# A change to a kernel

A Trainium2 kernel in raw Bass. Each change is traced through the code before it is run; then its result is given, and at the end why.

## The inputs

From the reference program:

~~~python
D_MODEL = 1024
BATCH = 1
SEQ = 256
DEPTH = 2
CONF_WIDTH = 512
CONF_KERNEL = 31
SSM_D_INNER = 1024
SSM_HEADDIM = 64
SSM_HEADS = SSM_D_INNER // SSM_HEADDIM
SSM_GROUPS = 2
SSM_STATE = 128
SSM_CONV = 4
SSM_CHUNK = 128
SSM_XBC = SSM_D_INNER + 2 * SSM_GROUPS * SSM_STATE
ATTN_HEADS = 8
ATTN_HEAD_DIM = 64
ATTN_WIDTH = ATTN_HEADS * ATTN_HEAD_DIM
MOBA_BLOCK = 256
MOBA_TOPK = 3
MOBA_Q_CHUNK = 64
FFN_DENSE = 2816
N_EXPERTS = 8
MOE_TOPK = 2
FFN_EXPERT = 3584
N_BRANCHES = 3
EPS = 1e-6
IN_SPLITS = (2 * CONF_WIDTH, SSM_D_INNER, SSM_XBC, SSM_HEADS, 3 * ATTN_WIDTH, N_BRANCHES * D_MODEL)
IN_WIDTH = 2 * CONF_WIDTH + SSM_D_INNER + SSM_XBC + SSM_HEADS + 3 * ATTN_WIDTH + N_BRANCHES * D_MODEL
kernel_name = 'hybrid_conformer_ssd_moba_moe_block'
~~~

The reference program's inputs, by name, type and shape:

~~~text
x: float32 [1, 256, 1024]
c: float32 [1, 1024]
norm1_w: float32 [2, 1024]
norm2_w: float32 [2, 1024]
ada_w: float32 [2, 1024, 6144]
ada_b: float32 [2, 6144]
w_in: float32 [2, 1024, 8208]
conf_conv_w: float32 [2, 31, 512]
conf_conv_b: float32 [2, 512]
conf_ln_w: float32 [2, 512]
conf_ln_b: float32 [2, 512]
conf_out: float32 [2, 512, 1024]
ssm_conv_w: float32 [2, 4, 1536]
ssm_conv_b: float32 [2, 1536]
ssm_dt_bias: float32 [2, 16]
ssm_A_log: float32 [2, 16]
ssm_D: float32 [2, 16]
ssm_norm_w: float32 [2, 1024]
ssm_out: float32 [2, 1024, 1024]
attn_out: float32 [2, 512, 1024]
mix_out: float32 [2, 1024, 1024]
ffn_w_gate: float32 [1, 1024, 2816]
ffn_w_up: float32 [1, 1024, 2816]
ffn_w_down: float32 [1, 2816, 1024]
moe_router_w: float32 [1, 1024, 8]
moe_router_b: float32 [1, 8]
moe_w_gate: float32 [1, 8, 1024, 3584]
moe_w_up: float32 [1, 8, 1024, 3584]
moe_w_down: float32 [1, 8, 3584, 1024]
final_norm_w: float32 [1024]
~~~

## The kernel

This version passes the check below. Parts that the changes do not touch are left out, as marked.

~~~python
import concourse.bass as bass
from concourse import mybir
from contextlib import ExitStack
P = 128
D_MODEL, SEQ, DEPTH = 1024, 256, 2
KT = D_MODEL // P
TT = SEQ // P
CONF_WIDTH, CONF_TAPS = 512, 31
CT = CONF_WIDTH // P
HEADS_S, GROUPS = 16, 2
DI = 1024
XT = 12
SSM_TAPS = 4
HEADS_A, DH = 8, 64
IN_WIDTH = 8208
DT_COL = 3584
FFN_DENSE, FFN_EXPERT, EXPERTS = 2816, 3584, 8
EPS = 1e-6
NEG = -1e30
PADC = CONF_TAPS - 1
VAL, GLU, Z, XBC, Q, K, V, GATE = 0, 4, 8, 16, 28, 32, 36, 40
W_CHUNKS = 32
LOOPED = 12
ADA_CHUNKS = 24
# ... lines 25 to 30 stand in the diff
GD, GE = FFN_DENSE // 256, FFN_EXPERT // 256
R_N1, R_N2, R_ADA, R_CB, R_LW, R_LB, R_SB, R_SN, R_FN = 0, 8, 16, 64, 68, 72, 76, 88, 96
ROWS = 104
def ring_plan():
    order = []
    for l in range(DEPTH):
        order += [("w", l, n) for n in range(W_CHUNKS)]
        order += [("conf", l, a) for a in range(2)] + [("attn", l, a) for a in range(2)]
        order += [("ssm", l, a) for a in range(4)] + [("mix", l, a) for a in range(4)]
        if l == 0:
            for g in range(GD):
                order += [("g", 0, g), ("u", 0, g)] + ([("d", 0, g - 1)] if g else [])
            order += [("d", 0, GD - 1)]
    plan, last, fills, nxt = {}, {}, [0] * SLOTS, 0
    for key in order:
        if key[0] in "gud":
            slot = {"g": 0, "u": 2, "d": 4}[key[0]] + key[2] % 2
        else:
            slot, nxt = nxt % SLOTS, nxt + 1
        fills[slot] += 1
        plan[key] = (slot, fills[slot], last.get(slot))
        last[slot] = key
    return order, plan, last, fills
def trunk(nc, x, c, norm1_w, norm2_w, ada_w, ada_b, w_in, conf_conv_w, conf_conv_b, conf_ln_w, conf_ln_b, conf_out,
# ... lines 55 to 63 left out
    with ctx:
# ... lines 65 to 69 left out
        proj = sb("proj", [P, 64, SEQ])
# ... lines 71 to 73 left out
        sq = sb("sq", [P, KT, SEQ])
# ... lines 75 to 81 left out
        ident = sb("ident", [P, P])
# ... lines 83 to 90 left out
        ccol = sb("ccol", [P, KT])
# ... lines 92 to 97 left out
        modc = sb("modc", [P, 48])
# ... lines 99 to 109 left out
        ps = ctx.enter_context(nc.psum_tensor("ps", [P, 8, 512], fp32))
        x_in = proj[:, 0:8, :].rearrange("p (t a) n -> p t (a n)", t=TT)
        xs_tm = proj[:, XBC:XBC + 8, :].rearrange("p (t a) n -> p t (a n)", t=TT)
        prev = proj[:, XBC + 8:XBC + 12, :].rearrange("p (g a) n -> p g (a n)", g=GROUPS)
        xdt = proj[:, 0:8, :].rearrange("p (t a) n -> p t (a n)", t=TT)
        xdtd = sq[:, 0:4, :].rearrange("p a n -> p (a n)")
        ao = proj[:, V:V + 4, :]
        ysq = proj[:, Q:Q + 8, :]
        merged = hT
        hm = proj[:, 0:4, :].rearrange("p (b j) n -> p b j n", b=2)
        sil = proj[:, 4:6, :]
        hsm = proj[:, 44:46, 0:P]
        pg_m = proj[:, 6:8, :]
        ysb = proj[:, 8:16, :].rearrange("p (t a) n -> p t (a n)", t=TT)
        xg = proj[:, 16:24, :]
        h_tm = proj[:, 24:32, :].rearrange("p (t a) n -> p t (a n)", t=TT)
        p_m = proj[:, 40:42, :]
        pgT = proj[:, 42:44, :]
        o_tm = proj[:, 48:56, :].rearrange("p (t a) n -> p t (a n)", t=TT)
        csq = cpad[:, :, 0:SEQ]
        crow = b_tm[0:KT, 0, :]
        ada_first = ([aring[:, i, :] for i in range(ADA_SLOTS)]
                     + [proj[:, 8 * i:8 * i + 8, :].rearrange("p a n -> p (a n)") for i in range(1, 5)]
                     + [xc[:, 0:8, :].rearrange("p a n -> p (a n)"), aring[:, 0, :]])
        seg = heads[:, 0:1024].rearrange("p (b r n) -> p b r n", b=2, r=4)
        cdec = heads[:, 1024:1536].rearrange("p (r n) -> p r n", r=4)
        sc = heads[:, 0:768].rearrange("p (b n) -> p b n", b=2)
        pT = heads[:, 768:1536].rearrange("p (b n) -> p b n", b=2)
        aacc = proj[:, GATE:GATE + ADA_CHUNKS, :]
        slot_i = sc[:, 0, 0:SEQ].bitcast(i32)
        prow, cwrow, swrow = (v_tm[:, 0:2, 128 * i:128 * i + 128] for i in range(3))
        dall = v_tm[:, 0:2, 384:384 + HEADS_S]
        rt = cdec[:, :, :].rearrange("p a b -> p (a b)")[:, 0:20 * TT * EXPERTS].rearrange(
            "p (i t e) -> p i t e", t=TT, e=EXPERTS)
        gr = xc[:, 0:6, :].rearrange("p (a b) n -> p a b n", a=3)
        full = [sem(f"ring_full{s}") for s in range(SLOTS)]
        x_in_s = sem("x_loaded")
        par_s = [sem(f"params_loaded{l}") for l in range(DEPTH)]
        cst_s = sem("consts_made")
        pcst = sem("pool_step")
        prow_s = sem("param_rows_transposed")
        pcol_s = sem("param_cols_ready")
        ccol_s = sem("c_act_ready")
        xtr_s = sem("x_transposed")
        x_s = sem("x_ready")
        sq_s = sem("norm_squares")
        st_s = sem("norm_sums")
        var_s = sem("norm_var")
        sd_s = sem("norm_sd")
        nx_s = sem("normed_tiles")
        h_s = sem("h_ready")
        c_in_s = sem("c_loaded")
        ctr_s = sem("c_transposed")
        afirst = [sem(f"ada_first_loaded{i}") for i in range(ADA_FIRST)]
        afull = [sem(f"ada_ring_full{s}") for s in range(ADA_SLOTS)]
        aacc_s = sem("ada_partial_ready")
        apool_s = sem("ada_partial_ready_pool")
        pstep = sem("pool_ada_step")
        atr_s = sem("ada_transposed")
        ared_s = sem("ada_reduced")
# ... lines 170 to 175 left out
        proj_s = sem("proj_mm")
        ev_s = sem("proj_evacuated")
# ... lines 178 to 188 left out
        xv_s = sem("xbc_conv")
# ... lines 190 to 201 left out
        ao_s = sem("attn_ready")
        xst_s = sem("xs_transposed")
        xse_s = sem("xs_tm_ready")
# ... lines 205 to 225 left out
        mg_s = sem("merge_step")
# ... lines 227 to 290 left out
        def _(sp):
# ... lines 292 to 294 left out
            for a in range(ADA_FIRST):
# ... lines 296 to 298 left out
                if a == ADA_FIRST - 1:
# ... lines 300 to 302 left out
            for key in ORDER:
# ... lines 304 to 307 left out
                if kind == "w":
                    src, dst = columns(w_in[l], 256 * a + (HEADS_S if 256 * a >= DT_COL else 0), 256), wide(s)
                elif kind == "conf":
                    src, dst = columns(conf_out[l], 512 * a, 512), half(s)
                elif kind == "attn":
                    src, dst = columns(attn_out[l], 512 * a, 512), half(s)
                elif kind == "ssm":
                    src, dst = columns(ssm_out[l], 256 * a, 256), wide(s)
                elif kind == "mix":
                    src, dst = columns(mix_out[l], 256 * a, 256), wide(s)
                elif kind == "g":
                    src, dst = columns(ffn_w_gate[0], 256 * a, 256), wide(s)
                elif kind == "u":
                    src, dst = columns(ffn_w_up[0], 256 * a, 256), wide(s)
                else:
                    src, dst = ffn_w_down[0][256 * a:256 * a + 256, :].rearrange("(j p) n -> p j n", p=P), rows2(s)
                sp.dma_start(dst, src).then_inc(full[s], 16)
# ... lines 325 to 353 left out
        def _(pool):
            g = nc.gpsimd
            g.memset(ident[:, :], 0.0).then_inc(pcst, 1)
            pool.wait_ge(pcst, 1)
            g.affine_select(out=ident[:, :], in_=ident[:, :], compare_op=ALU.not_equal, fill=1.0, base=0,
# ... lines 359 to 366 left out
                            pattern=[[1, P]], channel_multiplier=-1).then_inc(cst_s, 1)
            for c0 in (0, 256):
                g.affine_select(out=amask[:, c0:c0 + P], in_=amask[:, c0:c0 + P], compare_op=ALU.is_ge, fill=NEG,
                                base=0, pattern=[[-1, P]], channel_multiplier=1).then_inc(cst_s, 1)
            g.tensor_copy(slot_f[:, :], slot_i[:, :]).then_inc(cst_s, 1)
            g.memset(cpad[:, :, :], 0.0).then_inc(cst_s, 1)
            def ada_load(n):
                i = n - ADA_FIRST
                l, a, slot = n // ADA_CHUNKS, n % ADA_CHUNKS, (n + 1) % ADA_SLOTS
                if i < ADA_SLOTS:
                    pool.wait_ge(aacc_s, (2, ADA_FIRST)[i])
                else:
                    pool.wait_ge(apool_s, i - ADA_SLOTS + 1)
                g.dma_start(aring[:, slot, :].rearrange("p (k n) -> p k n", k=KT),
                            ada_w[l][:, 256 * a:256 * a + 256].rearrange("(k p) n -> p k n", p=P)
                            ).then_inc(afull[slot], 16)
            steps = 0
            for n in range(ADA_FIRST, ADA_FIRST + ADA_SLOTS):
                ada_load(n)
# ... lines 386 to 393 stand in the diff
                for half_k in (4, 2, 1):
                    last.then_inc(pstep, 1)
                    steps += 1
                    pool.wait_ge(pstep, steps)
                    dst = w[:, 0:half_k, :] if half_k > 1 else aacc[:, a, :].unsqueeze(1)
                    last = g.tensor_tensor(dst, w[:, 0:half_k, :], w[:, half_k:2 * half_k, :], ALU.add)
                last.then_inc(apool_s, 1)
                if n + ADA_SLOTS < DEPTH * ADA_CHUNKS:
                    ada_load(n + ADA_SLOTS)
        CONSTS = 7
        def param_loads(layer):
            def rows(v):
                return v.rearrange("(m p) -> m p", p=P)
            for l in (layer,):
                for src, r in ((norm1_w[l], R_N1), (norm2_w[l], R_N2), (ada_b[l], R_ADA), (conf_conv_b[l], R_CB),
                               (conf_ln_w[l], R_LW), (conf_ln_b[l], R_LB), (ssm_conv_b[l], R_SB),
                               (ssm_norm_w[l], R_SN), (final_norm_w, R_FN)):
                    v = rows(src)
                    yield prow[r:r + v.shape[0], l, :], v
                yield cwrow[0:CONF_TAPS * CT, l, :], conf_conv_w[l].rearrange("k (m p) -> (k m) p", p=P)
                yield swrow[0:SSM_TAPS * XT, l, :], ssm_conv_w[l].rearrange("k (m p) -> (k m) p", p=P)
            for l in (layer,):
                yield wdt[:, l, :, :], w_in[l][:, DT_COL:DT_COL + HEADS_S].rearrange("(k p) n -> p k n", p=P)
                yield dtb[:, l, :], ssm_dt_bias[l:l + 1, :].broadcast_to([P, HEADS_S])
                yield alog[:, l, :], ssm_A_log[l:l + 1, :].broadcast_to([P, HEADS_S])
                yield dall[:, l, :], ssm_D[l:l + 1, :].broadcast_to([P, HEADS_S])
            if layer == 0:
# ... lines 421 to 425 left out
        def _(pe):
# ... lines 427 to 429 left out
            nc.tensor.transpose(ps[:, 7, 0:KT], crow, ident[0:KT, 0:KT]).then_inc(ctr_s, 1)
            pe.wait_ge(x_in_s, 32)
            for m in range(KT):
                for t in range(TT):
                    last = nc.tensor.transpose(ps[:, m // 2, (m % 2) * SEQ + t * P:(m % 2) * SEQ + (t + 1) * P],
                                               x_in[:, t, m * P:(m + 1) * P], ident[:, :])
            last.then_inc(xtr_s, 1)
            pe.wait_ge(cst_s, CONSTS)
            def param_columns(l):
                pe.wait_ge(par_s[l], 16 * N_PARAMS[l])
                nc.tensor.transpose(ps[:, 5 + l, 0:ROWS], prow[0:ROWS, l, :], ident[0:ROWS, 0:ROWS])
                nc.tensor.transpose(ps[:, 5 + l, 128:128 + CONF_TAPS * CT], cwrow[0:CONF_TAPS * CT, l, :],
                                    ident[0:CONF_TAPS * CT, 0:CONF_TAPS * CT])
                nc.tensor.transpose(ps[:, 5 + l, 256:256 + SSM_TAPS * XT], swrow[0:SSM_TAPS * XT, l, :],
                                    ident[0:SSM_TAPS * XT, 0:SSM_TAPS * XT]).then_inc(prow_s, 1)
            def norm_sums(ni):
                for k in range(KT):
                    if k % 2 == 0:
                        pe.wait_ge(sq_s, KT // 2 * ni + k // 2 + 1)
                    last = mm(ps[:, 2, 0:SEQ], ones[:, :], sq[:, k, :], start=(k == 0), stop=(k == KT - 1))
                last.then_inc(st_s, 1)
            def ada_transpose(l, q):
                n = ADA_CHUNKS // 2 * l + q
                if l == 0 and 2 * q < ADA_FIRST:
                    pe.wait_ge(aacc_s, 2 * q + 2)
                else:
                    pe.wait_ge(apool_s, ADA_CHUNKS * l + 2 * q + 2 - ADA_FIRST)
                if n >= 2:
                    pe.wait_ge(ared_s, n - 1)
                for j in range(4):
                    last = nc.tensor.transpose(ps[:, ADA_BANK[l] + q % 2, j * P:(j + 1) * P],
                                               aacc[:, 2 * q + j // 2, (j % 2) * P:(j % 2 + 1) * P], ident[:, :])
                last.then_inc(atr_s, 1)
            def w_chunk(l, n, s, fill):
                pe.wait_ge(full[s], fill)
                for j in range(2):
                    for k in range(KT):
                        last = mm(ps[:, n % 2, j * SEQ:(j + 1) * SEQ], wide(s)[:, k, j * P:(j + 1) * P], hT[:, k, :],
                                  start=(k == 0), stop=(k == KT - 1))
                last.then_inc(proj_s, 1)
            def scores(l, h):
                if h >= 2:
                    pe.wait_ge(msk_s, HEADS_A * l + h - 1)
                p0 = DH * (h % 2)
                q, k = proj[p0:p0 + DH, Q + h // 2, :], proj[p0:p0 + DH, K + h // 2, :]
                mm(ps[:, 3 + h % 2, 0:P], q[:, 0:P], k[:, 0:P], start=True, stop=True)
                mm(ps[:, 3 + h % 2, P:P + SEQ], q[:, P:SEQ], k[:, :], start=True, stop=True).then_inc(sc_s, 1)
            def probs_transpose(l, h):
                pe.wait_ge(pr_s, HEADS_A * l + h + 1)
                for i in range(3):
                    last = nc.tensor.transpose(ps[:, 5 + h % 2, i * P:(i + 1) * P], sc[:, h % 2, (0, 1, 2)[i] * P:
                                               ((0, 1, 2)[i] + 1) * P], ident[:, :])
                last.then_inc(ptr_s, 1)
            def pv(l, h):
                pe.wait_ge(pte_s, HEADS_A * l + h + 1)
                if h >= 2 and h % 2 == 0:
                    pe.wait_ge(ao_s, 4 * l + h // 2)
# ... lines 487 to 500 left out
            def y_batch(l, k):
# ... lines 502 to 505 left out
                for r in range(4):
                    h = 4 * hb + r
                    p0, c0 = DH * (h % 2), (r // 2) * SEQ + cc * P
                    dst = ps[p0:p0 + DH, 5 + hb % 2, c0:c0 + P]
                    last = mm(dst, xdt[:, cc, h * DH:(h + 1) * DH], seg[:, k % 2, r, :], start=True, stop=(cc == 0))
                    if cc == 1:
                        last = mm(dst, prev[:, hb // 2, (h % 8) * DH:(h % 8 + 1) * DH], cdec[:, r, :],
                                  start=False, stop=True)
                last.then_inc(y_s, 1)
            def out_pair(l, idx, s, view, kk, cols, rhs):
                pair = 16 * l + idx
                if pair >= 2:
                    pe.wait_ge(mg_s, pair - 1)
                for j in range(2):
                    for k in range(kk):
                        last = mm(ps[:, idx % 2, j * SEQ:(j + 1) * SEQ], view(s)[:, k, (cols + j) * P:(cols + j + 1) * P],
                                  rhs[:, k, :], start=(k == 0), stop=(k == kk - 1))
                last.then_inc(om_s, 1)
            def gate_up(g_slot, u_slot, j, x_src, n, first=False):
                for w, c0 in ((g_slot, 0), (u_slot, SEQ)):
                    for k in range(KT):
                        if first and w == g_slot:
                            pe.wait_ge(h_s, KT + k + 1)
# ... lines 529 to 531 left out
            def down(slot, b, n, first, stop):
                for j in range(2):
                    for t in range((n + P - 1) // P):
                        rows = min(P, n - t * P)
                        for hf in range(2):
                            dst = ps[0:rows, 2 + 2 * t + hf, :] if rows > HALF else ps[HALF * hf:HALF * hf + rows, 4, :]
                            last = mm(dst, hm[:, b, j, t * P:t * P + rows],
# ... lines 539 to 541 left out
            for l in range(DEPTH):
                norm_sums(2 * l)
                if l == 0:
                    param_columns(0)
                    for q in range(ADA_FIRST // 2):
                        ada_transpose(0, q)
                for t in range(TT):
                    for k in range(KT):
                        if t == 0:
                            pe.wait_ge(h_s, 2 * KT * l + k + 1)
# ... lines 552 to 573 left out
                pe.wait_ge(xsil_s, 3 * (l + 1))
                for t in range(TT):
                    for q in range(2):
                        for m in range(4):
                            last = nc.tensor.transpose(ps[:, 3 + 2 * t + q, m * P:(m + 1) * P],
                                                       xc[:, 4 * q + m, t * P:(t + 1) * P], ident[:, :])
                        last.then_inc(xst_s, 1)
                for g in range(GROUPS):
                    last = nc.tensor.transpose(ps[:, 7, g * P:(g + 1) * P], xc[:, 8 + g, 0:P], ident[:, :])
                last.then_inc(xst_s, 1)
                pe.wait_ge(dt_s, l + 1)
                pe.wait_ge(cx_s, l + 1)
                for cc in range(TT):
                    mm(ps[:, 2, 336 + cc * HEADS_S:336 + (cc + 1) * HEADS_S], triu[:, :], dts[:, 4, cc, :],
                       start=True, stop=True)
                mm(ps[:, 2, 368:384], ones[:, :], dts[:, 4, 0, :], start=True, stop=True).then_inc(ac_s, 1)
                w_next(19)
                pe.wait_ge(csq_s, l + 1)
                pe.wait_ge(acs_s, l + 1)
# ... lines 593 to 603 stand in the diff
                        pe.wait_ge(xse_s, 5 * (l + 1))
                        for g in range(GROUPS):
                            for cc in range(TT):
                                last = mm(ps[:, 7, (2 * g + cc) * P:(2 * g + cc + 1) * P],
                                          xc[:, 8 + g, cc * P:(cc + 1) * P], xc[:, 10 + g, cc * P:(cc + 1) * P],
                                          start=True, stop=True)
                        last.then_inc(cb_s, 1)
                        pe.wait_ge(ev_s, 2 + W_CHUNKS * l + 20)
                        for t in range(TT):
                            for m in range(4):
                                last = nc.tensor.transpose(ps[:, 5 + t, m * P:(m + 1) * P],
                                                           proj[:, V + m, t * P:(t + 1) * P], ident[:, :])
                            last.then_inc(vt_s, 1)
                    if 1 <= i <= 4:
                        if i == 1:
                            pe.wait_ge(vtm_s, 2 * (l + 1))
                            pe.wait_ge(cbm_s, l + 1)
                        for h in (2 * i - 2, 2 * i - 1):
                            probs_transpose(l, h)
                    if i < 4:
                        for h in (2 * i, 2 * i + 1):
                            scores(l, h)
                    if 1 <= i <= 4:
                        for h in (2 * i - 2, 2 * i - 1):
                            pv(l, h)
                    if i == 4:
                        pe.wait_ge(xd_s, l + 1)
                        for g in range(GROUPS):
                            mm(ps[:, 5 + g, :], b_tm[:, g, :], xdtd[:, g * 512:(g + 1) * 512],
                               start=True, stop=True).then_inc(stt_s, 1)
                        acum_bcast(l, 0)
                    if i >= 5:
                        if i == 5:
                            pe.wait_ge(prev_s, 2 * (l + 1))
                        acum_bcast(l, i - 4)
                        y_batch(l, i - 5)
                pe.wait_ge(cu_s, l + 1)
                for idx in range(4):
                    if idx < 2:
                        pe.wait_ge(ev_s, 1 + W_CHUNKS * (l + 1) + idx)
                    s, n = slot_of(("conf", l, idx // 2))
                    pe.wait_ge(full[s], n)
                    out_pair(l, idx, s, half, CT, 2 * (idx % 2), cacc)
                    if idx == 0:
                        y_batch(l, 7)
                    if idx == 2:
                        pe.wait_ge(gsq_s, 2 * (l + 1))
                        for g in range(GROUPS):
                            for k in range(4):
                                last = mm(ps[:, 7, g * SEQ:(g + 1) * SEQ], ones[:, :], ysq[:, 4 * g + k, :],
                                          start=(k == 0), stop=(k == 3))
                        last.then_inc(gst_s, 1)
                for idx in range(4):
# ... lines 657 to 667 stand in the diff
                    pe.wait_ge(full[s], n)
                    out_pair(l, 12 + idx, s, wide, KT, 0, merged)
                norm_sums(2 * l + 1)
                if l == 0:
                    for g in range(GD):
                        gs, gn = slot_of(("g", 0, g))
                        us, un = slot_of(("u", 0, g))
                        pe.wait_ge(full[gs], gn)
                        pe.wait_ge(full[us], un)
                        for j in range(2):
                            pe.wait_ge(hm_s, 2 * g + j + 1)
                            gate_up(gs, us, j, hT, SEQ, g == 0 and j == 0)
                        if g:
                            dsl, dn = slot_of(("d", 0, g - 1))
                            pe.wait_ge(full[dsl], dn)
                            pe.wait_ge(hm_s, HM0 + 2 * g)
                            down(dsl, (g - 1) % 2, SEQ, g == 1, False)
                        ada_transpose(1, g)
                    dsl, dn = slot_of(("d", 0, GD - 1))
# ... lines 687 to 689 left out
                    ada_transpose(1, ADA_CHUNKS // 2 - 1)
                    pe.wait_ge(ye_s, 1)
                    pe.wait_ge(ared_s, ADA_CHUNKS)
                    for m in range(KT):
                        pe.wait_ge(cf_s, m + 1)
                        for t in range(TT):
                            last = nc.tensor.transpose(ps[:, 6 + m % 2, t * P:(t + 1) * P],
                                                       ysb[:, t, m * P:(m + 1) * P], ident[:, :])
                        last.then_inc(c_s, 1)
            for t in range(TT):
                for k in range(KT):
                    if t == 0:
                        pe.wait_ge(h_s, 3 * KT + k + 1)
# ... lines 703 to 705 left out
            for t in range(TT):
                for m in range(KT):
                    last = nc.tensor.transpose(ps[:, 2 + 2 * t + m // 4, (m % 4) * P:(m % 4 + 1) * P],
                                               hT[:, m, t * P:(t + 1) * P], ident[:, :])
# ... lines 710 to 739 left out
            with pe.Fori(0, EXPERTS) as e:
# ... lines 741 to 744 left out
                def small_expert():
# ... lines 746 to 755 left out
                    def group_down(gi, b, tiles, groups, first, stop):
                        pe.wait_ge(hm_s, tiles + HM0)
                        nc.tensor.transpose(ps[:, 4 + b, 0:P], hsm[:, b, :], ident[:, :]).then_inc(ht_s, 1)
# ... lines 759 to 817 left out
                def prepare(n):
# ... lines 819 to 821 left out
                    for st in range(slot_tiles):
                        for t in range(TT):
                            last = nc.tensor.transpose(ps[:, 6, st * SEQ + t * P:st * SEQ + (t + 1) * P],
                                                       pg_m[:, t, st * P:(st + 1) * P], ident[:, :])
# ... lines 826 to 836 left out
            for m in range(KT):
                pe.wait_ge(h_s, 2 * DEPTH * KT + m + 1)
                for t in range(TT):
                    last = nc.tensor.transpose(ps[:, 4 + 2 * (m // 4) + t, (m % 4) * P:(m % 4 + 1) * P],
                                               hT[:, m, t * P:(t + 1) * P], ident[:, :])
# ... lines 842 to 844 left out
        def _(act):
            a_ = nc.scalar.activation
            def norm_squares(ni):
                for i in range(KT // 2):
                    if ni == 0:
                        act.wait_ge(x_s, 1)
                    elif ni % 2:
                        act.wait_ge(mg_s, 8 * (ni - 1) + 12 + i + 1)
                    elif ni == 2:
# ... lines 854 to 856 left out
                    a_(sq[:, 2 * i:2 * i + 2, :], xT[:, 2 * i:2 * i + 2, :], ACT.Square).then_inc(sq_s, 1)
            act.wait_ge(ctr_s, 1)
            a_(ccol[:, :], ps[:, 7, 0:KT], ACT.Silu).then_inc(ccol_s, 1)
            for l in range(DEPTH):
                for dst, src in param_loads(l):
                    act.dma_start(dst, src).then_inc(par_s[l], 16)
# ... lines 863 to 873 left out
            def shift(ni, factor, shift_cols):
                for m in range(KT):
                    act.wait_ge(nx_s, KT * ni + m + 1)
                    a_(hT[:, m, :], sq[:, m, :], ACT.Identity, bias=shift_cols[:, m:m + 1],
                       scale=factor[:, m:m + 1]).then_inc(h_s, 1)
            def evac(l, n):
                act.wait_ge(proj_s, W_CHUNKS * l + n + 1)
                a_(proj[:, 2 * n:2 * n + 2, :], ps[:, n % 2, :].rearrange("p (a b) -> p a b", a=2),
# ... lines 882 to 894 left out
            for l in range(DEPTH):
                norm(2 * l)
                shift(2 * l, acolw[:, 0, :], modc[:, 0:KT])
# ... lines 898 to 905 left out
                a_(proj[:, GLU:GLU + CT, :], proj[:, GLU:GLU + CT, :], ACT.Sigmoid).then_inc(sig_s, 1)
                for n in range(4, 17):
                    evac(l, n)
                for q in range(3):
                    act.wait_ge(xv_s, 3 * l + q + 1)
                    a_(xc[:, 4 * q:4 * q + 4, :], xc[:, 4 * q:4 * q + 4, :], ACT.Silu).then_inc(xsil_s, 1)
                evac(l, 17)
                a_(proj[:, Z:Z + 8, :], proj[:, Z:Z + 8, :], ACT.Silu).then_inc(zs_s, 1)
# ... lines 914 to 916 left out
                for q in range(4):
                    act.wait_ge(xst_s, 5 * l + q + 1)
                    a_(xs_tm[:, q // 2, (q % 2) * 512:(q % 2 + 1) * 512], ps[:, 3 + q, :],
                       ACT.Copy).then_inc(xse_s, 1)
                act.wait_ge(xst_s, 5 * l + 5)
                a_(b_tm[:, :, :], ps[:, 7, 0:SEQ].rearrange("p (a b) -> p a b", a=2), ACT.Copy).then_inc(xse_s, 1)
# ... lines 923 to 962 left out
                for g in range(3):
                    a_(proj[:, GATE + 8 * g:GATE + 8 * g + 8, :], proj[:, GATE + 8 * g:GATE + 8 * g + 8, :],
                       ACT.Sigmoid).then_inc(gate_s, 1)
                for g in range(GROUPS):
                    act.wait_ge(yz_s, 4 * l + 2 * g + 2)
                    a_(ysq[:, 4 * g:4 * g + 4, :], proj[:, Z + 4 * g:Z + 4 * g + 4, :], ACT.Square).then_inc(gsq_s, 1)
# ... lines 969 to 971 left out
                shift(2 * l + 1, acolw[:, 1, :], modc[:, 24:32])
# ... lines 973 to 1007 left out
            for m in range(KT):
                act.wait_ge(nx_s, KT * 2 * DEPTH + m + 1)
                a_(hT[:, m, :], sq[:, m, :], ACT.Copy, scale=pcol[:, 0, R_FN + m:R_FN + m + 1]).then_inc(h_s, 1)
# ... lines 1011 to 1013 left out
        @block.vector
        def _(dve):
            v = nc.vector
            steps = [0]
            def then_wait(ins):
                steps[0] += 1
                ins.then_inc(vst, 1)
                dve.wait_ge(vst, steps[0])
            for s, n in ((ev_s, 2), (cv_s, CV0), (hm_s, HM0), (dn_s, DN0), (cf_s, CF0)):
                dve.sem_inc(s, n)
            v.memset(key9[:, :, EXPERTS:EXPERTS + 1], -1.0)
            v.memset(gate9[:, :, EXPERTS:EXPERTS + 1], 0.0)
            then_wait(v.memset(cntf[:, :], 0.0))
            dve.wait_ge(ccol_s, 1)
            def bc(ap, n):
                return ap.unsqueeze(1).broadcast_to([P, n, ap.shape[-1]])
            def ada_pair(a):
                for k in range(KT):
                    for i in (a, a + 1):
                        w = ada_first[i].rearrange("p (k n) -> p k n", k=KT)[:, k, :]
                        if k == 0:
                            dve.wait_ge(afirst[i], 16)
                            ins = v.tensor_scalar(aacc[:, i, :], w, ccol[:, 0:1], None, ALU.mult)
                        else:
                            dve.wait_ge(vst, steps[0] - (0 if i > a and k == KT - 1 else 1))
                            ins = v.scalar_tensor_tensor(aacc[:, i, :], w, ccol[:, k:k + 1], aacc[:, i, :],
                                                         ALU.mult, ALU.add)
                        if k < KT - 1:
                            steps[0] += 1
                            ins.then_inc(vst, 1)
                        else:
                            ins.then_inc(aacc_s, 1)
            def modulation(l, q0, q1):
                for q in range(q0, q1):
                    ada_reduce(l, q, modc)
                modulation_bias(l, q0, q1, modc)
            def ada_reduce(l, q, dst):
                dve.wait_ge(atr_s, ADA_CHUNKS // 2 * l + q + 1)
                v.tensor_reduce(dst[:, 4 * q:4 * q + 4],
                                ps[:, ADA_BANK[l] + q % 2, :].rearrange("p (a b) -> p a b", a=4),
                                AX.X, ALU.add).then_inc(ared_s, 1)
            def modulation_bias(l, q0, q1, src):
                dve.wait_ge(ared_s, ADA_CHUNKS // 2 * l + q1)
                c0, c1 = 4 * q0, 4 * q1
                then_wait(v.tensor_tensor(modc[:, c0:c1], src[:, c0:c1], pcol[:, l, R_ADA + c0:R_ADA + c1], ALU.add))
            def factor(l, part):
                s0, w0 = (8, R_N1) if part == 0 else (32, R_N2)
                then_wait(v.scalar_tensor_tensor(acolw[:, part, :], modc[:, s0:s0 + KT], 1.0,
                                                 pcol[:, l, w0:w0 + KT], ALU.add, ALU.mult))
            def rms(ni):
                rms_inverse(ni)
                rms_scale(ni)
            def rms_inverse(ni):
                dve.wait_ge(st_s, ni + 1)
                v.tensor_scalar(rs[:, 0, :], ps[:, 2, 0:SEQ], 1.0 / D_MODEL, EPS, ALU.mult, ALU.add).then_inc(var_s, 1)
                dve.wait_ge(sd_s, ni + 1)
                then_wait(v.reciprocal(rs[:, 2, :], rs[:, 1, :]))
            def rms_scale(ni):
                for m in range(KT):
                    v.tensor_tensor(sq[:, m, :], xT[:, m, :], rs[:, 2, :], ALU.mult).then_inc(nx_s, 1)
            def head_scores(l, h):
                b, n = h % 2, HEADS_A * l + h
# ... lines 1076 to 1106 left out
            def y_out(l, hb):
# ... lines 1108 to 1113 left out
                z = proj[:, Z + 2 * hb:Z + 2 * hb + 2, :]
                v.tensor_tensor(z, xc[:, 2 * hb:2 * hb + 2, :], z, ALU.mult).then_inc(yz_s, 1)
            def residual(l, idx, first_col):
                for j in range(2):
                    m = 2 * idx + j
                    last = v.scalar_tensor_tensor(xT[:, m, :], ps[:, idx % 2, j * SEQ:(j + 1) * SEQ],
                                                  modc[:, first_col + m:first_col + m + 1], xT[:, m, :],
# ... lines 1121 to 1135 left out
            for l in range(DEPTH):
                if l == 0:
# ... lines 1138 to 1140 left out
                    modulation(0, 0, ADA_FIRST // 2)
                    factor(0, 0)
                    rms_scale(0)
                else:
                    factor(l, 0)
# ... lines 1146 to 1159 left out
                then_wait(v.tensor_tensor(cpad[:, :, PADC:], proj[:, VAL:VAL + CT, :], proj[:, GLU:GLU + CT, :], ALU.mult))
# ... lines 1161 to 1171 left out
                for q in range(3):
                    dve.wait_ge(ev_s, 2 + W_CHUNKS * l + XBC // 2 + 2 * q + 2)
                    for tap in range(SSM_TAPS - 1, -1, -1):
                        sh = SSM_TAPS - 1 - tap
                        for m in range(4 * q, 4 * q + 4):
                            w = swcol[:, l, tap * XT + m:tap * XT + m + 1]
                            if sh == 0:
                                last = v.tensor_scalar(xc[:, m, :], proj[:, XBC + m, :], w,
                                                       pcol[:, l, R_SB + m:R_SB + m + 1], ALU.mult, ALU.add)
                            else:
                                last = v.scalar_tensor_tensor(xc[:, m, sh:], proj[:, XBC + m, 0:SEQ - sh], w,
                                                              xc[:, m, sh:], ALU.mult, ALU.add)
                        if sh < SSM_TAPS - 1:
                            then_wait(last)
                    last.then_inc(xv_s, 1)
                dve.wait_ge(cm_s, l + 1)
                then_wait(v.tensor_scalar(rs[:, 2, :], ps[:, 2, 0:SEQ], 1.0 / CONF_WIDTH, None, ALU.mult))
                v.tensor_tensor(cacc[:, :, :], cacc[:, :, :], bc(rs[:, 2, :], CT), ALU.subtract).then_inc(cx_s, 1)
                dve.wait_ge(ac_s, l + 1)
                then_wait(v.tensor_copy(acum[:, :, :], ps[:, 2, 336:368].rearrange("p (a b) -> p a b", a=2)))
                v.tensor_tensor(dec[:, 0, :], ps[:, 2, 368:384], acum[:, 0, :], ALU.subtract).then_inc(acs_s, 1)
                dve.wait_ge(cvar_s, l + 1)
                v.tensor_scalar(rs[:, 0, :], ps[:, 2, 0:SEQ], 1.0 / CONF_WIDTH, EPS, ALU.mult, ALU.add).then_inc(cvr_s, 1)
# ... lines 1195 to 1203 stand in the diff
                                ALU.mult).then_inc(cbm_s, 1)
                for i in range(1, 5):
                    for h in (2 * i - 2, 2 * i - 1):
                        head_scores(l, h)
                    for h in (2 * i - 2, 2 * i - 1):
                        head_probs(l, h)
                    if i == 1:
                        for t in range(TT):
                            last = v.tensor_tensor(xdt[:, t, :].rearrange("p (h d) -> p h d", d=DH),
                                                   xs_tm[:, t, :].rearrange("p (h d) -> p h d", d=DH),
                                                   dts[:, 3, t, :].unsqueeze(2).broadcast_to([P, HEADS_S, DH]), ALU.mult)
                        then_wait(last)
                        dve.wait_ge(dcy_s, l + 1)
                        v.tensor_tensor(xdtd.rearrange("p (h d) -> p h d", d=DH),
                                        xdt[:, 0, :].rearrange("p (h d) -> p h d", d=DH),
                                        dec[:, 1, :].unsqueeze(2).broadcast_to([P, HEADS_S, DH]), ALU.mult).then_inc(xd_s, 1)
                    dve.wait_ge(pv_s, HEADS_A * l + 2 * i)
                    v.tensor_copy(ao[:, i - 1, :], ps[:, 7, (i - 1) % 2 * SEQ:(i - 1) % 2 * SEQ + SEQ]).then_inc(ao_s, 1)
                for k in range(8):
                    seg_of(l, k)
                    lmat(l, k)
                    if k >= 2 and k % 2 == 0:
                        y_out(l, k // 2 - 1)
                dve.wait_ge(zs_s, l + 1)
                y_out(l, 3)
                dve.wait_ge(gate_s, 3 * (l + 1))
                def merge_conf(idx):
                    dve.wait_ge(om_s, 16 * l + idx + 1)
                    v.tensor_tensor(merged[:, 2 * idx:2 * idx + 2, :], ps[:, idx % 2, :].rearrange("p (a b) -> p a b", a=2),
                                    proj[:, GATE + 2 * idx:GATE + 2 * idx + 2, :], ALU.mult).then_inc(mg_s, 1)
                def merge_add(n, idx, g0):
                    dve.wait_ge(om_s, 16 * l + n + idx + 1)
                    g = proj[:, g0 + 2 * idx:g0 + 2 * idx + 2, :]
                    then_wait(v.tensor_tensor(g, ps[:, idx % 2, :].rearrange("p (a b) -> p a b", a=2), g, ALU.mult))
                    v.tensor_tensor(merged[:, 2 * idx:2 * idx + 2, :], merged[:, 2 * idx:2 * idx + 2, :], g,
                                    ALU.add).then_inc(mg_s, 1)
                for idx in range(3):
                    merge_conf(idx)
                dve.wait_ge(gst_s, l + 1)
                v.tensor_scalar(gr[:, 0, :, :], ps[:, 7, :].rearrange("p (a b) -> p a b", a=2), 1.0 / 512, EPS,
                                ALU.mult, ALU.add).then_inc(gv_s, 1)
                merge_conf(3)
                dve.wait_ge(gsd_s, l + 1)
                then_wait(v.reciprocal(gr[:, 2, :, :], gr[:, 1, :, :]))
                merge_add(4, 0, GATE + 16)
                for m in range(KT):
# ... lines 1250 to 1259 stand in the diff
                    last.then_inc(mg_s, 1)
                dve.wait_ge(mg_s, 16 * (l + 1))
                rms(2 * l + 1)
                if l == 0:
                    for T in range(2 * GD):
                        g = T // 2
                        dve.wait_ge(sil_s, T + 1)
                        dve.wait_ge(dn_s, g + 1)
                        v.tensor_tensor(hm[:, g % 2, T % 2, :], sil[:, T % 2, :], ps[:, T % 2, SEQ:2 * SEQ],
                                        ALU.mult).then_inc(hm_s, 1)
                        if T % 2 == 0 and T:
                            ada_reduce(1, T // 2 - 1, modn)
                    for q in range(GD - 1, ADA_CHUNKS // 2):
                        ada_reduce(1, q, modn)
                    for m in range(KT):
                        dve.wait_ge(c_s, m + 1)
                        v.scalar_tensor_tensor(xT[:, m, :], ps[:, 6 + m % 2, 0:SEQ], modc[:, 40 + m:41 + m], xT[:, m, :],
                                               ALU.mult, ALU.add).then_inc(cf_s, 1)
                    dve.wait_ge(cf_s, CF0 + KT)
                    modulation_bias(1, 0, ADA_CHUNKS // 2, modn)
# ... lines 1280 to 1317 left out
            def merge(products):
                for m in range(KT):
                    dve.wait_ge(c_s, products(m))
                    v.scalar_tensor_tensor(xT[:, m, :], ps[:, 6 + (m + 1) % 2, 0:SEQ], modc[:, 40 + m:41 + m],
# ... lines 1322 to 1412 left out
~~~

## The check

Each version is built for the chip and then run in the instruction-level simulator with its race detector on. The run must end, and the outputs must be finite and agree with the reference within bounds. A version can fail by a data race, a semaphore race, a deadlock, NaN or inf, wrong values, a read of memory that it has not written, or a refusal by the build. The simulator fills memory that was never written with NaN and refuses most reads of bytes that still belong to an earlier tile.

## Change 1, to the kernel above

~~~diff
--- before.py
+++ after.py
@@ -25,6 +25,7 @@
 ADA_FIRST = 8
 SLOTS = 6
 ADA_SLOTS = 2
+ADA_EARLY = 13
 ADA_BANK = (3, 6)
 HALF = 64
 SIZES = (HALF, 128, 160, 192, 256)
@@ -386,8 +387,10 @@
             pool.wait_ge(ccol_s, 1)
             for n in range(ADA_FIRST, DEPTH * ADA_CHUNKS):
                 a, slot = n % ADA_CHUNKS, (n + 1) % ADA_SLOTS
+                if n == ADA_EARLY:
+                    pool.wait_ge(xv_s, 3)
                 if n == ADA_CHUNKS:
-                    pool.wait_ge(mg_s, 12)
+                    pool.wait_ge(h_s, 2 * KT)
                 pool.wait_ge(afull[slot], 16 * ((n - ADA_FIRST) // ADA_SLOTS + 1))
                 w = aring[:, slot, :].rearrange("p (k n) -> p k n", k=KT)
                 last = g.tensor_tensor(w, w, ccol[:, :].unsqueeze(2).broadcast_to([P, KT, 256]), ALU.mult)
@@ -593,11 +596,6 @@
                 for k in range(CT):
                     last = mm(ps[:, 2, 0:SEQ], ones[:, :], csq[:, k, :], start=(k == 0), stop=(k == CT - 1))
                 last.then_inc(cvar_s, 1)
-                if l == 0:
-                    pe.wait_ge(xse_s, 5)
-                    for q in range(ADA_FIRST // 2, ADA_CHUNKS // 2):
-                        ada_transpose(0, q)
-                    pe.wait_ge(ared_s, ADA_CHUNKS // 2)
                 for i in range(12):
                     w_next(20 + i)
                     if i == 0:
@@ -657,11 +655,15 @@
                     s, n = slot_of(("attn", l, idx // 2))
                     pe.wait_ge(full[s], n)
                     out_pair(l, 4 + idx, s, half, 4, 2 * (idx % 2), ao)
+                    if l == 0:
+                        ada_transpose(0, ADA_FIRST // 2 + idx)
                 pe.wait_ge(gn_s, l + 1)
                 for idx in range(4):
                     s, n = slot_of(("ssm", l, idx))
                     pe.wait_ge(full[s], n)
                     out_pair(l, 8 + idx, s, wide, KT, 0, proj[:, Z:Z + 8, :])
+                    if l == 0:
+                        ada_transpose(0, ADA_FIRST // 2 + 4 + idx)
                 pe.wait_ge(mg_s, 16 * l + 12)
                 for idx in range(4):
                     s, n = slot_of(("mix", l, idx))
@@ -1195,9 +1197,8 @@
                 dve.wait_ge(csd_s, l + 1)
                 then_wait(v.reciprocal(rs[:, 2, :], rs[:, 1, :]))
                 v.tensor_tensor(cacc[:, :, :], cacc[:, :, :], bc(rs[:, 2, :], CT), ALU.mult).then_inc(cn_s, 1)
-                if l == 0:
-                    modulation(0, ADA_FIRST // 2, ADA_CHUNKS // 2)
-                factor(l, 1)
+                if l:
+                    factor(l, 1)
                 dve.wait_ge(cb_s, l + 1)
                 v.tensor_tensor(cbm[:, :, :, :].rearrange("p a b c -> p (a b) c"),
                                 ps[:, 7, :].rearrange("p (a b) -> p a b", a=4), bc(triu[:, :], 4),
@@ -1250,10 +1251,19 @@
                     last = v.scalar_tensor_tensor(proj[:, Z + m, :], proj[:, Z + m, :], pcol[:, l, R_SN + m:R_SN + m + 1],
                                                   gr[:, 2, m // 4, :], ALU.mult, ALU.mult)
                 last.then_inc(gn_s, 1)
+                if l == 0:
+                    ada_reduce(0, ADA_FIRST // 2, modc)
                 for idx in range(1, 4):
                     merge_add(4, idx, GATE + 16)
+                    if l == 0:
+                        ada_reduce(0, ADA_FIRST // 2 + idx, modc)
                 for idx in range(4):
                     merge_add(8, idx, GATE + 8)
+                    if l == 0:
+                        ada_reduce(0, ADA_FIRST // 2 + 4 + idx, modc)
+                if l == 0:
+                    modulation_bias(0, ADA_FIRST // 2, ADA_CHUNKS // 2, modc)
+                    factor(0, 1)
                 for idx in range(4):
                     dve.wait_ge(om_s, 16 * l + 12 + idx + 1)
                     last = residual(l, idx, 16)
~~~

### Trace

1. The hunks, in order.
- Header: a new constant `ADA_EARLY = 13`.
- Pool: before chunk 13 there is a new `pool.wait_ge(xv_s, 3)`. Before chunk 24, `mg_s >= 12` becomes `h_s >= 2 * KT` = 16.
- PE, after the conformer variance sums: the layer-0 block goes. It held the wait `xse_s >= 5`, `ada_transpose(0, 4..11)` and the wait `ared_s >= 12`.
- PE, attn and ssm output loops: `ada_transpose(0, 4 + idx)` and `ada_transpose(0, 8 + idx)` are added. They use banks 3 and 4, `aacc`, `apool_s`, `ared_s` and `atr_s`.
- DVE, after `cn_s`: `modulation(0, 4, 12)` goes, and `factor(0, 1)` no longer runs there for layer 0.
- DVE, merges: `ada_reduce(0, 4..11, modc)` is interleaved, followed by `modulation_bias(0, 4, 12, modc)` and `factor(0, 1)`.

2. Pool wait at 13: can it block? `xv_s` rises once per q in the DVE SSM convolution, so it reaches 3 in layer 0. That convolution needs evacuations up to chunk 13 (`ev_s` at 2 + 8 + 4 + 2 = 16) and nothing from Pool beyond chunk 7. Layer-0 modulation before it covers only q 0..3, which `ada_pair` supplies on DVE. The wait is met.

3. Pool wait at 24: `h_s` is incremented by `shift`, 8 per norm, so 16 means that `shift(1)` has finished. `shift(1)` follows `rms(1)`, which follows `dve.wait_ge(mg_s, 16)`. Every gate read in the layer-0 merges precedes that. Pool's layer-1 partials into `aacc[:, 0..23]` therefore come after the gates are used. `ada_transpose(1, g)` runs in the FFN loop after norm 1, so no cycle appears there.

4. Counts of the moved transposes. For q = 4, n = 4: the wait is `apool_s >= 0 + 8 + 2 - 8` = 2, chunks 8 and 9, and `ared_s >= 3`, already met. For q = 7: `apool_s >= 8`, `ared_s >= 6`. For q = 11: `apool_s >= 16`, `ared_s >= 10`. DVE runs `ada_reduce(0, 4)` after `merge_add(4, 0)` and one more per later merge, so the reduces follow the transposes in the same order.

5. Does PE and DVE alternation close a cycle? At attn idx = 2, `out_pair` has pair 6 and waits `mg_s >= 5`. That is `merge_add(4, 0)`, before `ada_reduce(0, 4)`. Then `ada_transpose(0, 6)` waits `ared_s >= 5`, the reduce of q = 4, whose `atr_s >= 5` came from idx = 0. At ssm idx = 0, PE waits `gn_s >= 1`; DVE raises it before `ada_reduce(0, 4)`. At ssm idx = 3, `ada_transpose(0, 11)` waits `ared_s >= 10`, q = 9, reduced after the merge of ssm idx 1. No cycle.

6. PSUM banks 3 and 4. Among their earlier printed users are `scores` and the xs transposes. `ada_transpose(0, 4)` follows `out_pair` with pair 4, which waited `mg_s >= 3`. DVE reaches that merge only after all head work, all `seg_of`/`lmat` calls and `y_out(0, 3)`, so DVE's use of the score banks is over. The body of `acum_bcast` is left out, but its DVE consumers are in that same earlier stretch. Output pairs use banks 0 and 1, group sums bank 7. No bank conflict shows.

7. `modc` and `factor`. `ada_reduce` writes columns 16..47, and `modulation_bias` waits `ared_s >= 12` before reading them. `residual(l, idx, 16)` first reads column 16 after it. `factor` has its own `then_wait`. The removed `factor(0, 1)` is replaced before `shift(1)`. This closes.

8. What bytes does `aacc` own? `aacc = proj[:, GATE:GATE + ADA_CHUNKS, :]` with GATE = 40, so `aacc[:, a]` is `proj[:, 40 + a]`. Chunks 8..23 are `proj` tiles 48..63. The projection loop `for i in range(12): w_next(20 + i)` produces w chunks 20..31, and `evac` writes `proj[:, 2 * n:2 * n + 2, :]`: tiles 40,41 for n = 20, tiles 48,49 for n = 24, tiles 62,63 for n = 31. These are the gates, later put through the in-place Sigmoid on `proj[:, GATE + 8 * g ...]` and read by the merges. The two uses share all of tiles 48..63.

9. What kept them apart? Before the change, PE took all transposes q 4..11 and then waited `ared_s >= 12` before `w_next(20)`. The evacuation waits `proj_s`, so every Pool write and PE read of tiles 48..63 preceded every gate write by ACT. That whole block is removed, and nothing in the diff gives `aacc` another home.

10. Is Pool ordered with ACT in some other way? Pool's chunk 13 ends with a `g.tensor_tensor` into `aacc[:, 13, :]`, tile 53. It waits `xv_s >= 3`, `afull`, `ccol_s` and `pstep`; none comes from evac 26, which writes tiles 52 and 53. In the other direction, evac 26 waits `proj_s >= 27`. PE's printed waits on that path (`full`, `xse_s`, `cbm_s`, `vtm_s`, `pr_s` and similar) come from SP's ring and from ACT and DVE work. The first remaining PE wait on layer-0 `apool_s` is in the attn output loop, after all twelve w chunks. Chunk 23 into tile 63 against evac 31 is the same. Chunks 8..12, tiles 48..52, have no `xv_s` wait, yet no printed wait holds evac 24 behind them.

11. Could a left-out ACT line carry the order? Lines 923 to 962 of ACT hold the gate evacuations and are unchanged. A wait there on complete layer-0 Pool partials could order writes, but the gates would then overwrite partials that PE has not transposed. A wait there on `ared_s` 12 would block for ever, since those reduces now follow the merges. No such line is shown, and none could make the program right.

12. The values, if the race is passed over. `ada_transpose(0, 4)` reads tiles 48 and 49 after the merge has begun, and `dve.wait_ge(gate_s, 3)` puts that merge after all sigmoids. If Pool wrote first, PE transposes sigmoid gates in place of ada partials, so `modc[:, 16:]` is wrong. If Pool wrote last, the merges multiply by ada partials. The conformer merge reads tiles 40..47 and is spared; the ssm merge reads 48..55 and the attn merge 56..63. `merge_add` also writes its product into the gate tile, so DVE writes and Pool writes may meet too. Either order gives wrong numbers, all finite.

13. Weighing. Semaphore counts, PSUM banks and the wait graph close. The missing order between Pool's `aacc` writes and ACT's gate evacuations on tiles 48..63 holds on every schedule, and with the race detector on it is met in the projection loop, before any output is compared. Wrong values stand behind it. The forecast is a data race on `proj`, between Pool's last add of an ada chunk and an ACT gate evacuation or sigmoid.

Verdict before the run: it fails with a data race (chance of passing: 3 in 100).

### Result

The version failed with a data race.

~~~text
RaceCondition: Single-core race (core 0)
WRITE(proj) without proper synchronization with prior op WRITE(proj) which is Pool instruction #22, but this WRITE is only synchronized with Pool instructions through #16.
Prior Instruction I-466 :  PL TensorTensor wait:S[pool_ada_step]>=3 out=[dt.float32@proj_set+12288:[[16384, 128], [1, 256]]] in=[dt.float32@aring_set+2048:[[4096, 128], [1, 256]], dt.float32@aring_set+2304:[[4096, 128], [1, 256]]] op=AluOpType.add  update:S[ada_partial_ready_pool]++1
Current Instruction I-6724 : ACT Activation wait:S[proj_mm]>=25 out=[dt.float32@proj_set+12288:[[16384, 128], [1, 512]]] in=[dt.float32@ps_set:[[4096, 128], [1, 512]], 0, 1, 0] func=ActivationFunctionType.Copy  update:S[proj_evacuated]++1
~~~

## Trying a fix

Steps 8 to 10 found this fault. Pool instruction I-466 writes `aacc[:, 8, :]`, tile 48, at byte offset 12288 elements times 4 into `proj`; ACT I-6724 is `evac(0, 24)`, waiting `proj_mm` 25. The transposes of q 4..11 must precede w chunk 24, in banks then free.

~~~diff
--- before.py
+++ after.py
@@ -598,4 +598,9 @@
                 last.then_inc(cvar_s, 1)
                 for i in range(12):
+                    if l == 0 and i == 4:
+                        pe.wait_ge(msk_s, HEADS_A)
+                        for q in range(ADA_FIRST // 2, ADA_CHUNKS // 2):
+                            ada_transpose(0, q)
+                        pe.wait_ge(ared_s, ADA_CHUNKS // 2)
                     w_next(20 + i)
                     if i == 0:
@@ -656,6 +661,4 @@
                     pe.wait_ge(full[s], n)
                     out_pair(l, 4 + idx, s, half, 4, 2 * (idx % 2), ao)
-                    if l == 0:
-                        ada_transpose(0, ADA_FIRST // 2 + idx)
                 pe.wait_ge(gn_s, l + 1)
                 for idx in range(4):
@@ -663,6 +666,4 @@
                     pe.wait_ge(full[s], n)
                     out_pair(l, 8 + idx, s, wide, KT, 0, proj[:, Z:Z + 8, :])
-                    if l == 0:
-                        ada_transpose(0, ADA_FIRST // 2 + 4 + idx)
                 pe.wait_ge(mg_s, 16 * l + 12)
                 for idx in range(4):
@@ -1207,4 +1208,7 @@
                     for h in (2 * i - 2, 2 * i - 1):
                         head_scores(l, h)
+                    if l == 0 and i == 4:
+                        for q in range(ADA_FIRST // 2, ADA_CHUNKS // 2):
+                            ada_reduce(0, q, modc)
                     for h in (2 * i - 2, 2 * i - 1):
                         head_probs(l, h)
@@ -1252,14 +1256,8 @@
                                                   gr[:, 2, m // 4, :], ALU.mult, ALU.mult)
                 last.then_inc(gn_s, 1)
-                if l == 0:
-                    ada_reduce(0, ADA_FIRST // 2, modc)
                 for idx in range(1, 4):
                     merge_add(4, idx, GATE + 16)
-                    if l == 0:
-                        ada_reduce(0, ADA_FIRST // 2 + idx, modc)
                 for idx in range(4):
                     merge_add(8, idx, GATE + 8)
-                    if l == 0:
-                        ada_reduce(0, ADA_FIRST // 2 + 4 + idx, modc)
                 if l == 0:
                     modulation_bias(0, ADA_FIRST // 2, ADA_CHUNKS // 2, modc)
~~~

PE now reads tiles 48 to 63 after Pool's counts and before w chunk 24, whose `proj_s` releases the first ACT overwrite. The `msk_s` wait likely frees banks 3 and 4 of heads 6 and 7, and `ared_s` 12 frees them for `acum_bcast`. The risk is a cycle: `head_scores` or a left-out ACT step might need w chunk 24 first, or `msk_s` might rise only in `head_probs`. The names and the `scores` wait speak against both. Chance of passing: 82 in 100.

The patched version passed the check.

The pass shows that the race is gone once Pool's writes and PE's reads of `aacc` come before the gate evacuations into the same tiles; it was not run on a chip. The patch cures the fault but adds more order than the bytes of `proj` need: by those bytes only q = 4 must precede w chunk 24, while q = 5..11 could each wait for their own chunk, 25..31, so "must precede w chunk 24" is too strong. `apool_s` 16 in `ada_transpose(0, 11)` holds PE there for all sixteen partials. It gives up the moved transposes and reduces, and keeps both Pool waits and the late `modulation_bias` and `factor`. That `msk_s` frees banks 3 and 4, and that `acum_bcast` needs them afterwards, were guesses at left-out lines, and no run tested that wait alone.

## Why change 1 failed

Bytes that a buffer shares with another may be overwritten only once their last write and their last read are ordered before the overwrite. The message reports the write half, Pool's write against ACT's; the Trainium skill's architecture overview also calls unsynchronised access a real hazard. Before the change, the PE block ahead of `w_next(20)` gave that order through `apool_s`, `ared_s` and then `proj_s`. On a chip the harm is real: the transposes come after the gates occupy these tiles, so partials or gates are lost.

The trace in hindsight. The forecast was right. Steps 8 to 10 decided it. Step 10 leads with chunk 13 and evac 26 and also names chunks 8..12 against evac 24; the race reported falls in that second group. Step 6 on banks 3 and 4 partly rested on the left-out `acum_bcast`; the run stopped before the output loops, so its claim stays untested there. Step 11 argued about left-out ACT lines, and the message shows that none ordered this write. Step 12's second fault, transposes after gate use, was not run, and "all finite" there is a guess. The patched version lacks that fault: q 4..11 are transposed before w chunk 24, ahead of the evacuations into tiles 48..63.

To carry over. When a change moves a consumer with its semaphore waits later in a queue, list every alias of the consumed buffer and check that each later overwrite, here the gate evacuations into `proj`, is still ordered behind both the producer and the moved read.
